# A change to a kernel

A Trainium2 kernel in raw Bass. Each change is traced through the code before it is run; then its result is given, and at the end why.

## The inputs

From the reference program:

~~~python
D_MODEL = 1024
BATCH = 1
SEQ = 512
DEPTH = 1
N_META = 16
ATT_HEADS = 8
ATT_HEAD_DIM = D_MODEL // 16
ATT_WIDTH = ATT_HEADS * ATT_HEAD_DIM
KV_LATENT = D_MODEL // 8
IDX_HEADS = 4
IDX_DIM = D_MODEL // 16
TOPK_MAX = 256
Q_BLOCK = 128
ML_HEADS = 4
ML_V_DIM = D_MODEL // 8
ML_QK_DIM = ML_V_DIM // 2
ML_WIDTH = ML_HEADS * ML_V_DIM
ML_CHUNK = 64
CONV_WIDTH = 4
GATE_SOFTCAP = 15.0
M_INIT = -1e30
D_FF = ((8 * D_MODEL // 3 + 255) // 256) * 256
LN_EPS = 1e-5
IN_SIZES = (ATT_WIDTH, KV_LATENT, IDX_HEADS * IDX_DIM, IDX_DIM, IDX_HEADS,
            2 * ML_HEADS * ML_QK_DIM, ML_WIDTH, ML_WIDTH, ML_HEADS, ML_HEADS)
D_IN = sum(IN_SIZES)
kernel_name = "hymba_dsa_mlstm_macaron_deepnorm"
_drawn_inputs = setup_inputs
def setup_inputs(seed: int = 0) -> dict:
    key = jax.random.key(seed)
    ks = jax.random.split(key, 24)
    beta = (8 * DEPTH) ** -0.25
    f32 = jnp.float32
    def nrm(k, shape, scale):
        return jax.random.normal(k, shape, f32) * scale
    return {
        "x": nrm(ks[0], (BATCH, SEQ, D_MODEL), 1.0),
        "meta_tokens": nrm(ks[1], (N_META, D_MODEL), 1.0),
        "ln1_g": 1.0 + nrm(ks[2], (DEPTH, D_MODEL), 0.02),
        "ln1_b": nrm(ks[3], (DEPTH, D_MODEL), 0.02),
        "ffn1_w_gate": nrm(ks[4], (DEPTH, D_MODEL, D_FF), D_MODEL ** -0.5),
        "ffn1_w_up": nrm(ks[5], (DEPTH, D_MODEL, D_FF), D_MODEL ** -0.5),
        "ffn1_w_down": nrm(ks[6], (DEPTH, D_FF, D_MODEL), D_FF ** -0.5 * beta),
        "w_in": nrm(ks[7], (DEPTH, D_MODEL, D_IN), D_MODEL ** -0.5),
        "w_uk": nrm(ks[8], (DEPTH, ATT_HEADS, ATT_HEAD_DIM, KV_LATENT), ATT_HEAD_DIM ** -0.5),
        "w_uv": nrm(ks[9], (DEPTH, ATT_HEADS, KV_LATENT, ATT_HEAD_DIM), KV_LATENT ** -0.5),
        "kv_norm_g": 1.0 + nrm(ks[10], (DEPTH, KV_LATENT), 0.02),
        "conv_w": nrm(ks[11], (DEPTH, CONV_WIDTH, 2 * ML_HEADS * ML_QK_DIM), CONV_WIDTH ** -0.5),
        "b_igate": nrm(ks[12], (DEPTH, ML_HEADS), 0.1),
        "b_fgate": jnp.linspace(3.0, 6.0, ML_HEADS, dtype=f32)[None, :] + nrm(ks[13], (DEPTH, ML_HEADS), 0.1),
        "ml_norm_g": 1.0 + nrm(ks[14], (DEPTH, ML_WIDTH), 0.02),
        "w_out": nrm(ks[15], (DEPTH, D_MODEL, D_MODEL), D_MODEL ** -0.5 * beta),
        "ln2_g": 1.0 + nrm(ks[16], (DEPTH, D_MODEL), 0.02),
        "ln2_b": nrm(ks[17], (DEPTH, D_MODEL), 0.02),
        "ffn2_w_gate": nrm(ks[18], (DEPTH, D_MODEL, D_FF), D_MODEL ** -0.5),
        "ffn2_w_up": nrm(ks[19], (DEPTH, D_MODEL, D_FF), D_MODEL ** -0.5),
        "ffn2_w_down": nrm(ks[20], (DEPTH, D_FF, D_MODEL), D_FF ** -0.5 * beta),
        "ln3_g": 1.0 + nrm(ks[21], (DEPTH, D_MODEL), 0.02),
        "ln3_b": nrm(ks[22], (DEPTH, D_MODEL), 0.02),
    }
def setup_inputs(seed=0):
    import zlib
    import numpy as np
    out = dict(_drawn_inputs(seed))
    spreads = {}
    factors = {'kv_norm_g': 8.0,
     'b_igate': 64.0,
     'ml_norm_g': 44.838,
     'ln2_g': 2.832,
     'ln2_b': 2.835,
     'ln3_g': 7.568,
     'ln3_b': 7.78}
    for name, (base, spread) in spreads.items():
        noise = np.random.default_rng([zlib.crc32(name.encode()), seed]).standard_normal(out[name].shape)
        drawn = base * np.exp(spread * noise) if base else spread * noise
        out[name] = __import__('jax').numpy.asarray(drawn.astype(out[name].dtype))
    for name, factor in factors.items():
        out[name] = (out[name] * factor).astype(out[name].dtype)
    return out
~~~

## The kernel

This version passes the check below. Parts that the changes do not touch are left out, as marked.

~~~python
from contextlib import ExitStack
import numpy as np
import concourse.bass as bass
from concourse import mybir
F32 = mybir.dt.float32
F32R = mybir.dt.float32r
ALU = mybir.AluOpType
ACT = mybir.ActivationFunctionType
AX = mybir.AxisListType
P = 128
D = 1024
KT = D // P
N_META = 16
SEQ = 512
T = N_META + SEQ
# ... lines 16 to 27 left out
ATT_SCALE = ATT_D ** -0.5
K_SCALE = 64 ** -0.5
START = [0] + [N_META + P * j for j in range(4)]
ROWS = [N_META] + [P] * 4
NT = len(START)
END = [s + r for s, r in zip(START, ROWS)]
# ... lines 34 to 36 left out
UW = 2048
HALF_W = UW // 2
# ... lines 39 to 41 left out
FFN_UNITS = FT + 2 * KT
MIX_UNITS = 14
UNIT0 = {0: 0, 2: FFN_UNITS + MIX_UNITS}
MIX0 = FFN_UNITS
N_PROJ = 10
LATE_UNITS = {1: 12, 3: 13, 5: 14}
GROUPS = 2 * (NT - 1)
VW = ML_DV + 2
V_G = [0, 16]
V_B = [8, 24]
# ... lines 52 to 57 stand in the diff
def build(nc, a, out):
    ctx = ExitStack()
    with ctx:
        def sb(name, shape, dt=F32, scope=ctx):
            return scope.enter_context(nc.sbuf_tensor(name, shape, dt))
        def sem(name):
            return ctx.enter_context(nc.semaphore(name))
        ps = ctx.enter_context(nc.psum_tensor("ps", [P, 8, 512], F32))
# ... lines 66 to 68 left out
        wraw = sb("wraw", [P, 2, UW])
        whi = sb("whi", [P, 2, UW], F32R)
        wlo = sb("wlo", [P, 2, UW], F32R)
        sil = sb("sil", [P, 2, T])
# ... lines 73 to 75 left out
        vec = sb("vec", [P, NV])
# ... lines 77 to 80 left out
        def flat(v, p):
            return v if p == 0 else v[:, N_META:T]
# ... lines 83 to 90 left out
        def part(v, p, e):
            return v[:, e * HT:(e + 1) * HT] if p == 0 else v[:, N_META + e * HALF_SEQ:N_META + (e + 1) * HALF_SEQ]
        def part_bank(b, p, e):
            return ps[:, b + e, 0:(HT, HALF_SEQ)[p]]
        def parts(v, p):
            return halves(v) if p == 0 else halves(v[:, N_META:T])
        def part_banks(b, p):
            return ps[:, b:b + 2, 0:(HT, HALF_SEQ)[p]]
        split_scope = ExitStack()
        xh = sb("xh", [P, KT, T], F32R, split_scope)
        xl = sb("xl", [P, KT, T], F32R, split_scope)
# ... lines 102 to 140 left out
        bst3 = sil[:, 0, 0:4 * KT * 6].rearrange("p (j n) -> p j n", j=4)
        mv3 = sil[:, 0, 192:200].rearrange("p (j n) -> p j n", j=4)
        sd3, rstd3 = sil[:, 0, 200:204], sil[:, 0, 204:208]
# ... lines 144 to 157 left out
        kw = sil[:, :, :].rearrange("p e t -> p (e t)")[:, 0:1024].rearrange("p (i f) -> p i f", i=4)
        e_arg, k_arg = sil[0:4, 0, :], sil[0:4, 1, :]
# ... lines 160 to 183 left out
        gate0_lo = sem("gate0_lo")
        w_hi = sem("w_hi")
        w_lo = sem("w_lo")
        w_used = sem("w_used")
        F = []
        for p in range(3):
            names = ["gate_done", "silu_done", "mul_done", "hh_done", "hl_done"] if p != 1 else []
# ... lines 191 to 197 stand in the diff
        par_in = sem("par_in")
        pad_ready = sem("pad_ready")
        idx_done = sem("idx_done")
        relu_done = sem("relu_done")
        acc_done = sem("acc_done")
        idx_masked = sem("idx_masked")
        keep_ready = sem("keep_ready")
# ... lines 205 to 277 left out
        def filled(eng, use):
            if use % 2 == 0:
                eng.wait_ge(half_done, use // 2 + 1)
            else:
                eng.wait_ge(w_used, MIX0 + use // 2 + 1)
# ... lines 283 to 288 left out
        def slot3(t, s, n):
            return t[:, s, 0:(UW // n if n != P else UW // P) * n].rearrange("p (k n) -> p k n", n=n)
        @block.sync
        def _(sp):
# ... lines 293 to 298 left out
            def slot_free(u, first):
                if not first:
                    sp.wait_ge(w_lo, u - 1)
# ... lines 302 to 340 left out
            def mixer():
                for n in range(MIX_UNITS):
                    u = MIX0 + n
# ... lines 344 to 346 left out
                    if n == 1:
# ... lines 348 to 350 left out
                        continue
                    if n == 3:
                        load_mixer_params()
                    if n < N_PROJ:
                        c0 = {0: C_QI, 2: C_QA, 3: C_QA + 256, 4: C_QK, 5: C_QK + 256, 6: C_V, 7: C_V + 256,
                              8: C_O, 9: C_O + 256}[n]
                        src = w_in[:, :, c0:c0 + 256]
                    else:
                        src = w_out[:, :, (n - N_PROJ) * 256:(n - N_PROJ + 1) * 256]
                    for k0 in (0, 4):
                        sp.dma_start(dst[:, k0:k0 + 4, :], src[:, k0:k0 + 4, :]).then_inc(raw_in[s], 16)
# ... lines 362 to 384 left out
        def _(pool):
# ... lines 386 to 395 left out
            def x_lo(k, hi_sem, n, done, p):
                pool.wait_ge(hi_sem, n)
                pool.tensor_tensor(flat(xl[:, k, :], p), flat(x[:, k, :], p), flat(xh[:, k, :], p).bitcast(F32), ALU.subtract)\
                    .then_inc(done, 1)
            def sums(p):
                s = F[p]
# ... lines 402 to 410 left out
                zs, ss = flat(zsum, p), flat(ssum, p)
                def add(m, sq_slot, n):
                    pool.wait_ge(s["z_done"], n)
                    pool.tensor_tensor(zs, zs, flat(x[:, m, :], p), ALU.add).then_inc(s["zsum_done"], 1)
                    pool.wait_ge(s["sq_done"], n)
                    pool.tensor_tensor(ss, ss, flat(sil[:, sq_slot, :], p), ALU.add).then_inc(s["sums_done"], 1)
                    pool.wait_ge(s["zsum_done"], n)
                    pool.wait_ge(s["sums_done"], n + 2)
                if p != 1:
                    with pool.Fori(0, KT // 2 - 1) as i:
                        for e in range(2):
                            add(2 * i + e, e, 2 * i + (e + 1))
                    add(KT - 2, 0, KT - 1)
                    return
# ... lines 425 to 431 stand in the diff
                pool.wait_ge(w_hi, u + 1)
                pool.tensor_tensor(wlo[:, u % 2, :], wraw[:, u % 2, :], whi[:, u % 2, :].bitcast(F32), ALU.subtract)\
                    .then_inc(w_lo, 1)
            def mixer():
                pool.wait_ge(w_used, FFN_UNITS)
                pool.memset(up[:, :, 0:CONV - 1], 0.0).then_inc(pad_ready, 1)
                link(pool.memset(sel, 0.0))
# ... lines 439 to 441 left out
                link(pool.memset(selp, 0.0))
                pool.affine_select(out=selp.rearrange("p (c e n) -> p c e n", c=2, e=2),
                                   in_=selp.rearrange("p (c e n) -> p c e n", c=2, e=2),
                                   compare_op=ALU.not_equal, fill=1.0, base=0, pattern=[[-2, 2], [-1, 2], [0, 64]],
                                   channel_multiplier=1).then_inc(pad_ready, 1)
                pool.memset(v1[:, :, :, ML_DV:VW], 1.0).then_inc(pad_ready, 1)
                link(pool.memset(keep8[:, :, :], TAKEN))
# ... lines 449 to 458 stand in the diff
                    pool.affine_select(out=d, in_=d, compare_op=ALU.is_ge, fill=-MASKED if j == 1 else MASKED, base=0,
                                       pattern=[[-1, P]], channel_multiplier=1).then_inc(idx_masked, 1)
                def causal_mask(j):
                    pool.wait_ge(bias_ready, j)
                    d = sc[:, SC_OFF[j] + START[j]:SC_OFF[j] + END[j]]
                    pool.affine_select(out=d, in_=d, compare_op=ALU.is_ge, fill=UNPICKED, base=0,
                                       pattern=[[-1, P]], channel_multiplier=1).then_inc(mask_ready, 1)
# ... lines 466 to 470 left out
                pool.wait_ge(w_lo, MIX0 + 6)
                mix_lo(6)
                causal_mask(1)
                mix_lo(7)
# ... lines 475 to 477 left out
                mix_lo(8)
                decay_mask(2)
                decay_mask(3)
                mix_lo(9)
                causal_mask(3)
                mix_lo(N_PROJ)
                causal_mask(NT - 1)
                for h in range(ML_H):
                    pool.wait_ge(yml_hi, h + 1)
                    pool.tensor_tensor(xl[:, 4 + h, N_META:T], yml(h), xh[:, 4 + h, N_META:T].bitcast(F32),
                                       ALU.subtract)\
                        .then_inc(yml_lo, 1)
                mix_lo(N_PROJ + 1)
# ... lines 491 to 498 left out
        def _(act):
# ... lines 500 to 509 left out
            def input_hi():
                for k in range(KT):
# ... lines 512 to 514 left out
                    if k == KT // 2:
                        act.wait_ge(raw_in[0], 32)
                        act.activation(whi[:, 0, HALF_W:UW], wraw[:, 0, HALF_W:UW], ACT.Copy).then_inc(w_hi, 1)
                    if k == KT - 2:
                        hi(1, 1, UW, False, first=True)
                    act.wait_ge(x_copied, k + 1)
                    act.activation(xh[:, k, :], x[:, k, :], ACT.Copy).then_inc(xin_hi, 1)
            def ffn(p):
                s, u0, late = F[p], UNIT0[p], p > 0
                def hidden(f, e, first):
# ... lines 525 to 527 left out
                    act.activation(cols(sil[:, e, :], p), bank(4 * e, p), ACT.Silu).then_inc(s["silu_done"], 1)
                    act.wait_ge(s["mul_done"], f + 1)
                    act.activation(flat(hh[:, f, :], p), flat(ht[:, e, :], p), ACT.Copy).then_inc(s["hh_done"], 1)
                hidden(0, 0, True)
                hi(u0 + 2, 0, UW, late)
                hidden(1, 1, True)
                with act.Fori(1, FT // 2 - 1) as i:
                    for e in range(2):
                        hi(2 * i + (u0 + 1 + e), 1 - e, UW, late)
                        hidden(2 * i + e, e, False)
                hi(u0 + FT - 1, 1, UW, late)
# ... lines 539 to 557 left out
            def last_rows(t):
# ... lines 559 to 562 left out
                act.activation(sd3[:, 2 * t:2 * t + 2], mv3[:, 2 * t:2 * t + 2, 1], ACT.Sqrt).then_inc(sd3_done, 1)
# ... lines 564 to 567 left out
            def square(p, m, e):
                s = F[p]
                act.wait_ge(s["z_done"], m + 1)
                act.wait_ge(s["sums_done"], m + 1)
                act.activation(flat(sil[:, e, :], p), flat(x[:, m, :], p), ACT.Square).then_inc(s["sq_done"], 1)
            def norm(p):
                s = F[p]
                for e in range(2):
                    act.wait_ge(s["z_done"], KT + e)
                    act.wait_ge(s["sums_done"], KT)
                    act.activation(part(sil[:, 1, :], p, e), part(x[:, KT - 1, :], p, e), ACT.Square).then_inc(s["sq_done"], 1)
# ... lines 579 to 585 stand in the diff
                for k in range(KT):
                    act.wait_ge(s["norm_done"], k + 1)
                    if k == 0:
# ... lines 589 to 596 stand in the diff
            def mixer():
                for c in range(2):
                    proj_out(c, ps[:, 2 * c, :], qi[:, c, N_META:T])
# ... lines 600 to 606 stand in the diff
                act.wait_ge(c_ms, 1)
                act.activation(crms[:, 1, :], crms[:, 0, :], ACT.Sqrt).then_inc(c_sd, 1)
                for c in range(2):
                    act.wait_ge(ki_turned, c + 1)
                    r = slice(64 * c, 64 * c + 64)
                    act.activation(kit[r, 0:END[3]], ps[r, 4 + 2 * c, 0:END[3]], ACT.Copy)
                    act.activation(kit[r, END[3]:T], ps[r, 5 + 2 * c, 0:P], ACT.Copy).then_inc(ki_ready, 1)
                proj_out(4, ps[:, 0, :], qa[:, 0, N_META:T])
                for k in range(4 * (NT - 1)):
# ... lines 616 to 619 left out
                    src = keys(ROWS[j], END[j], 4 + 2 * (k % 2))
                    dst = like_keys(sil[0:ROWS[j], k % 2, 0:END[j]], END[j])
                    act.activation(dst, src, ACT.Relu).then_inc(relu_done, 1)
                act.wait_ge(gate_in, 1)
                link(act.activation(gate[:, :, :], gate[:, :, :], ACT.Tanh, scale=1.0 / SOFTCAP))
                link(act.activation(gate2[:, :, :], gate[:, :, 4:8], ACT.Exp, scale=-SOFTCAP))
                act.activation(gate2[:, :, :], gate2[:, :, :], ACT.Ln, bias=1.0).then_inc(gate_act, 1)
# ... lines 627 to 630 left out
                hi(MIX0 + 4, 0, UW, False)
                for c in range(2):
                    proj_out(6 + c, ps[:, 2 * c, :], qa[:, 2 + c, N_META:T])
                hi(MIX0 + 5, 1, UW, True)
                act.wait_ge(pad_ready, 1)
                def qk_out(n):
                    for c in range(2):
                        proj_out(2 * n + c, pair(2 * c), halves(up[:, 2 * (n - 4) + c, CONV - 1:CONV - 1 + T]))
                    hi(MIX0 + n + 2, n % 2, UW, True)
                def v_out(n, part):
                    h0 = 2 * (n - 6)
                    if part == 0:
                        proj_out(2 * n, ps[:, 0:2, :].rearrange("p b (j h v) -> p (b j) h v", j=2, h=2),
                                 v1[:, 0:4, h0:h0 + 2, 0:ML_DV])
                    else:
                        proj_out(2 * n + 1, ps[:, 2, 0:256].rearrange("p (h v) -> p h v", h=2),
                                 v1[:, 4, h0:h0 + 2, 0:ML_DV])
                        hi(MIX0 + n + 2, n % 2, UW, True)
# ... lines 649 to 653 left out
                def decays(h):
                    act.wait_ge(nm_spread, h + 1)
                    for j in range(1, NT):
                        act.activation(wts[:, j - 1, place[h], :], ps[:, 5 + h % 2, (j - 1) * P:j * P], ACT.Relu,
                                       bias=tok[:, j, h:h + 1], scale=-1.0).then_inc(arg_done, 1)
                    act.wait_ge(arg_done, 4 * (h + 1))
                    act.activation(wts[:, :, place[h], :], wts[:, :, place[h], :], ACT.Exp, scale=-1.0).then_inc(exp_done, 1)
# ... lines 661 to 668 left out
                act.activation(tok[:, :, 0:4], tt[:, :, 0:4], ACT.Copy, scale=-1.0).then_inc(tok_ready, 1)
# ... lines 670 to 687 left out
                hi(MIX0 + 10, 0, UW, True)
# ... lines 689 to 699 left out
                for m in range(KT - 1):
                    square(1, m, m % 2)
                    if m in LATE_UNITS:
                        hi(MIX0 + LATE_UNITS[m], LATE_UNITS[m] % 2, UW, True)
            def mlstm_sd():
                act.wait_ge(ml_var, 1)
                act.activation(mls[:, 0, :], mls[:, 0, :], ACT.Sqrt).then_inc(ml_sd, 1)
            def mlstm_hi(h):
                act.wait_ge(yml_ready, h + 1)
                act.activation(xh[:, 4 + h, N_META:T], yml(h), ACT.Copy).then_inc(yml_hi, 1)
            def attention():
                def exps(G, qs):
                    j, g = 1 + G // 2, G % 2
                    n = END[j]
                    for q in qs:
# ... lines 715 to 721 left out
                        act.activation(pbuf[G % 2][:, q, 0:n], sil[:, k % 2, 0:n], ACT.Exp,
                                       bias=nmax[:, j, h:h + 1], scale=ATT_SCALE,
# ... lines 724 to 734 left out
                for G in range(GROUPS + 1):
                    for half in range(2):
# ... lines 737 to 744 left out
                        if (G, half) == (2, 1):
                            hi(MIX0 + 11, 1, UW, True)
# ... lines 747 to 759 left out
            def att_hi(j):
                act.wait_ge(yt_turned, j)
                act.activation(xh[:, 0:4, START[j]:END[j]], ps[:, 2, :].rearrange("p (c r) -> p c r", c=4),
# ... lines 763 to 772 left out
        def _(pe):
            def split_product(s, col, k, b, first, last, data, p=0, passes=(0, 1, 2)):
                w_h, w_l = whi[:, s, col:col + P], wlo[:, s, col:col + P]
                a_h, a_l = data
                for n, (w, v) in enumerate(((w_h, a_h), (w_l, a_h), (w_h, a_l))):
                    if n in passes:
# ... lines 779 to 781 left out
            X = (xh, xl)
# ... lines 783 to 787 left out
                    pe.wait_ge(rows_in[k // 4], 16 * 2)
                for j in range(NT):
                    dst = ps[:, b, START[j]:END[j]] if j < 4 else ps[:, b + 1, 0:P]
                    tp = pe.transpose(dst, xin[0:ROWS[j], j, k * P:(k + 1) * P], ident[0:ROWS[j], 0:ROWS[j]])
                tp.then_inc(x_turned, 1)
            def ffn(p):
                s, u0 = F[p], UNIT0[p]
                x_hi, x_ready = (xin_hi, x_split) if p == 0 else (F[1]["hi_done"], F[1]["split_done"])
# ... lines 796 to 802 stand in the diff
                                    mm.then_inc(w_used if m else s["gate_done"], 1)
                if p == 0:
                    pe.wait_ge(const_ready, 2)
                    keep_warm(WARM_START)
                    for k in range(4):
                        turn(k)
                    pe.wait_ge(gate0_lo, 1)
                    first_unit(range(4), (0,))
                    pe.wait_ge(w_lo, 1)
# ... lines 812 to 821 left out
                else:
                    pe.wait_ge(w_lo, u0 + 1)
                    first_unit(range(KT), (0, 1))
                def gate_up(f, u, e):
                    pe.wait_ge(w_lo, u + 1)
# ... lines 827 to 836 left out
                def down(m, b, u):
                    for half in range(2):
                        pe.wait_ge(w_lo, u + (half + 1))
# ... lines 840 to 872 left out
            def first_down_by_tokens(u):
                for e, half, k0, k1 in ((0, 0, 0, HALF_FT), (1, 0, 0, 4), (0, 1, 0, HALF_FT), (1, 0, 4, HALF_FT),
                                        (1, 1, 0, HALF_FT)):
                    pe.wait_ge(w_lo, u + (half + 1))
                    for k in range(k0, k1):
                        kk = half * HALF_FT + k
                        w_h, w_l = whi[:, half, k * P:(k + 1) * P], wlo[:, half, k * P:(k + 1) * P]
                        a_h, a_l = part(hh[:, kk, :], 0, e), part(hl[:, kk, :], 0, e)
                        dst = part_bank(2, 0, e)
# ... lines 882 to 886 left out
                    if (e, half) == (0, 1):
                        mm.then_inc(F[0]["part_done"], 1)
                    elif e == 1 and k1 == HALF_FT:
                        mm.then_inc(w_used, 1)
            def last_out_by_tokens():
                s = (MIX0 + MIX_UNITS - 1) % 2
                for e in range(2):
                    tokens = slice(N_META + e * HALF_SEQ, N_META + (e + 1) * HALF_SEQ)
                    for k in range(KT):
                        w_h, w_l = whi[:, s, k * 256 + P:(k + 1) * 256], wlo[:, s, k * 256 + P:(k + 1) * 256]
                        dst = part_bank(0, 1, e)
                        pe.matmul(dst, w_h, xh[:, k, tokens], start=(k == 0), stop=False)
                        pe.matmul(dst, w_l, xh[:, k, tokens], start=False, stop=False)
                        mm = pe.matmul(dst, w_h, xl[:, k, tokens], start=False, stop=(k == KT - 1))
                        if (e, k) == (1, 4):
                            stats(1, 0)
                    mm.then_inc(w_used if e else F[1]["part_done"], 1)
            def down_by_tokens(u, turn_z):
                s = F[2]
# ... lines 906 to 911 left out
                for t in range(2):
                    t0 = N_META + t * HALF_SEQ
                    for half in range(2):
                        pe.wait_ge(w_lo, u + (half + 1))
# ... lines 916 to 934 left out
            def stats(p, e):
                s = F[p]
# ... lines 937 to 939 left out
                for b, v in ((4, zsum), (6, ssum)):
                    pe.matmul(part_bank(b, p, e), mean_w[:, :], part(v, p, e), start=True, stop=False)
                    done, last = ("z_done", x[:, KT - 1, :]) if b == 4 else ("sq_done", sil[:, 1, :])
                    pe.wait_ge(s[done], KT + e)
                    pe.matmul(part_bank(b, p, e), mean_w[:, :], part(last, p, e), start=False, stop=True)\
                        .then_inc(s["stats_done"], 1)
            def by_feature(n, use, mc, p=0):
                u = MIX0 + n
# ... lines 948 to 950 left out
            def by_token(dst, j, w_h, w_l):
                for k in range(KT):
                    t0 = START[j]
                    v_h, v_l = xh[:, k, t0:t0 + P], xl[:, k, t0:t0 + P]
                    for n, (v, w) in enumerate(((v_h, w_h(k)), (v_l, w_h(k)), (v_h, w_l(k)))):
                        mm = pe.matmul(dst, v, w, start=(k == 0 and n == 0), stop=(k == KT - 1 and n == 2))
                return mm
            def bank_pair_free(use):
                if use >= 2:
                    pe.wait_ge(proj_evac, use - 1)
            def unit(n, p=0):
                pe.wait_ge(w_lo, MIX0 + n + 1)
# ... lines 963 to 976 stand in the diff
            def mixer():
                s = MIX0 % 2
# ... lines 979 to 990 stand in the diff
                for k in range(4):
                    q_a0(k)
                pe.wait_ge(proj_evac, 4)
                for c in range(2):
                    for j in range(NT):
                        b, o = (4 + 2 * c, START[j]) if j < 4 else (5 + 2 * c, 0)
                        c0 = S_KI - 64 * c
# ... lines 998 to 1004 left out
                for k in range(4 * (NT - 1)):
# ... lines 1006 to 1015 left out
                    if k % 2 == 1:
                        kk = k // 2
                        mm = split_product((MIX0 + 2) % 2, kk * 256 + P, kk, 2, kk == 0, kk == KT - 1, X, 1)
                mm.then_inc(w_used, 1)
                pe.wait_ge(w_lo, MIX0 + 4)
# ... lines 1021 to 1029 left out
                def turn_rows(src, b):
                    for j in range(NT):
                        dst = ps[0:4, b, START[j]:END[j]] if j < 4 else ps[0:4, b + 1, 0:P]
                        mm = pe.transpose(dst, src[0:ROWS[j], j, 0:4], ident[0:ROWS[j], 0:ROWS[j]])
# ... lines 1034 to 1041 left out
                for j in range(NT):
                    for c, src in ((0, ig_row), (4, b_row), (8, k_arg)):
                        mm = pe.transpose(ps[:, 6, 12 * j + c:12 * j + c + 4], src[:, START[j]:START[j] + P], ident[0:4, 0:4])
# ... lines 1045 to 1053 left out
                unit_v(6)
# ... lines 1055 to 1057 left out
                unit_v(7)
# ... lines 1059 to 1075 left out
                for n in range(N_PROJ, MIX_UNITS):
                    for c in range(2):
                        if (n, c) == (MIX_UNITS - 1, 1):
                            last_out_by_tokens()
                            continue
# ... lines 1081 to 1086 left out
            def out_product(n, c, ks, first):
                m = 2 * (n - N_PROJ) + c
                s = (MIX0 + n) % 2
                if first:
                    pe.wait_ge(w_lo, MIX0 + n + 1)
                    if m >= 4:
                        pe.wait_ge(F[1]["z_done"], m - 3)
# ... lines 1094 to 1097 left out
            def o_half(use, k0=0, k1=KT):
                n, c = 8 + (use - 16) // 2, use % 2
                if k0 == 0:
                    pe.wait_ge(w_lo, MIX0 + n + 1)
                    bank_pair_free(use)
                for k in range(k0, k1):
                    mm = split_product((MIX0 + n) % 2, k * 256 + c * P, k, 2 * c, k == 0, k == KT - 1, X, 1)
# ... lines 1105 to 1263 left out
        def _(dve):
# ... lines 1265 to 1269 left out
            def lo(u, s, width):
                dve.wait_ge(w_hi, u + 1)
                dve.tensor_tensor(wlo[:, s, 0:width], wraw[:, s, 0:width], whi[:, s, 0:width].bitcast(F32), ALU.subtract)\
                    .then_inc(w_lo, 1)
            def inputs():
                for k in range(KT):
                    b = 4 + 2 * (k % 2)
                    if k in (3, 4):
                        w = slice(0, HALF_W) if k == 3 else slice(HALF_W, UW)
                        dve.wait_ge(gate0_hi if k == 3 else w_hi, 1)
                        dve.tensor_tensor(wlo[:, 0, w], wraw[:, 0, w], whi[:, 0, w].bitcast(F32), ALU.subtract)\
                            .then_inc(gate0_lo if k == 3 else w_lo, 1)
# ... lines 1282 to 1284 left out
            def residual(p, m, b, c):
# ... lines 1286 to 1292 left out
                dve.scalar_tensor_tensor(ht[:, b // 2, N_META:T] if p == 2 else z, bank(b, p), c, z, ALU.mult, ALU.add)\
                    .then_inc(F[p]["z_done"], 1)
            def ffn(p):
                s, u0 = F[p], UNIT0[p]
                def hidden(f, e):
                    dve.wait_ge(w_used, f + (u0 + 1))
                    dve.wait_ge(s["silu_done"], f + 1)
                    dve.tensor_tensor(cols(ht[:, e, :], p), bank(4 * e + 2, p), cols(sil[:, e, :], p), ALU.mult)\
                        .then_inc(s["mul_done"], 1)
                    dve.wait_ge(s["hh_done"], f + 1)
                    dve.tensor_tensor(flat(hl[:, f, :], p), flat(ht[:, e, :], p), flat(hh[:, f, :], p).bitcast(F32), ALU.subtract)\
                        .then_inc(s["hl_done"], 1)
                if p == 0:
                    lo(u0 + 1, 1, UW)
                hidden(0, 0)
                lo(u0 + 2, 0, UW)
                hidden(1, 1)
                with dve.Fori(1, FT // 2 - 1) as i:
                    for e in range(2):
                        lo(2 * i + (u0 + 1 + e), 1 - e, UW)
                        hidden(2 * i + e, e)
                lo(u0 + FT - 1, 1, UW)
                hidden(FT - 2, 0)
                lo(u0 + FT, 0, DOWN_W)
                hidden(FT - 1, 1)
                lo(u0 + FT + 1, 1, DOWN_W)
                lo(u0 + FT + 2, 0, DOWN_W)
                for m in range(2):
# ... lines 1321 to 1323 left out
                    lo(2 * m + (u0 + FT + 3), 1, DOWN_W)
                    lo(2 * m + (u0 + FT + 4), 0, DOWN_W)
                if p == 0:
                    dve.wait_ge(vec_turned, 1)
                    dve.tensor_copy(vec[:, :], ps[:, 7, 0:NV]).then_inc(vec_ready, 1)
                with dve.Fori(1, KT // 2 - 1) as i:
                    for e in range(2):
# ... lines 1331 to 1334 left out
                        lo(2 * m + (u0 + FT + 3), 1, DOWN_W)
                        lo(2 * m + (u0 + FT + 4), 0, DOWN_W)
# ... lines 1337 to 1339 left out
                lo(u0 + FT + 15, 1, DOWN_W)
# ... lines 1341 to 1346 left out
            def norm_rows():
                def last_residual(t):
                    if t == 0:
                        dve.wait_ge(F[2]["gate_done"], FT + 1)
# ... lines 1351 to 1354 left out
                    dve.scalar_tensor_tensor(ht[:, 1, w], ps[:, 2 + t, 0:HALF_SEQ], 0.5 / ALPHA, x[:, KT - 1, w],
                                             ALU.mult, ALU.add).then_inc(F[2]["z_done"], 1)
                def variance(t):
# ... lines 1358 to 1365 left out
                    dve.tensor_scalar(v, v, EPS / ALPHA ** 2, None, ALU.add).then_inc(var3_done, 1)
# ... lines 1367 to 1369 left out
                def centre(q):
                    v = half_row(zrow, q)
                    dve.scalar_tensor_tensor(v, v, mv3[:, q // 2, 0:1], gb[:, 0, (q % 2) * 512:(q % 2 + 1) * 512],
                                             ALU.subtract, ALU.mult).then_inc(centred, 1)
                def finish(q):
                    dve.wait_ge(centred, q + 1)
                    v = half_row(zrow, q)
                    dve.scalar_tensor_tensor(v, v, rstd3[:, q // 2:q // 2 + 1], gb[:, 1, (q % 2) * 512:(q % 2 + 1) * 512],
                                             ALU.mult, ALU.add).then_inc(out_dve, 1)
# ... lines 1379 to 1398 left out
            def norm(p):
                s = F[p]
                eps = EPS / ALPHA ** 2
                n_sub = [0]
                def last_residual(e):
                    if e == 0:
                        dve.wait_ge(s["part_done"], 1)
                    else:
                        dve.wait_ge(w_used, MIX0 if p == 0 else MIX0 + MIX_UNITS)
                    z = part(x[:, KT - 1, :], p, e)
# ... lines 1409 to 1418 stand in the diff
                    dve.wait_ge(s["sd_done"], e + 1)
                    dve.reciprocal(part_bank(6, p, e), part(sil[:, 1, :], p, e)).then_inc(s["rstd_done"], 1)
                def centre(z, mean):
                    dve.tensor_tensor(z, z, mean, ALU.subtract).then_inc(s["sub_done"], 1)
                    n_sub[0] += 1
                def scale(z, rstd):
                    dve.wait_ge(s["sub_done"], n_sub[0])
                    return dve.tensor_tensor(z, z, rstd, ALU.mult)
                def half_centres(e):
                    for k in range(early):
                        centre(part(x[:, k, :], p, e), part_bank(4, p, e))
                def half_scales(e):
                    dve.wait_ge(s["rstd_done"], e + 1)
                    for k in range(early):
                        ins = scale(part(x[:, k, :], p, e), part_bank(6, p, e))
                        if e == 1:
                            ins.then_inc(s["norm_done"], 1)
                early = 3 if p == 0 else 1
                last_residual(0)
                variance(0)
                half_centres(0)
                if p == 1:
                    last_residual(1)
                inverse(0)
# ... lines 1443 to 1449 stand in the diff
                half_scales(1)
                centre(parts(x[:, early, :], p), part_banks(4, p))
                for k in range(early, KT):
                    n = n_sub[0]
                    if k + 1 < KT:
# ... lines 1455 to 1461 stand in the diff
                dve.wait_ge(par_in, 16 * 5)
                dve.tensor_tensor(gate[:, :, :], cs[:, :, S_IF:S_IF + 8], bg[:, :].unsqueeze(1).broadcast_to([P, NT, 8]), ALU.add)\
                    .then_inc(gate_in, 1)
                sq = qk_flat[:, 0:NT * LAT].rearrange("p (j c) -> p j c", j=NT)
# ... lines 1466 to 1471 stand in the diff
                link(dve.tensor_tensor(cmat, cmat, crms[:, 0, :].unsqueeze(2).broadcast_to([P, NT, LAT]), ALU.mult))
                dve.tensor_tensor(cmat, cmat, kvg[:, :].unsqueeze(1).broadcast_to([P, NT, LAT]), ALU.mult).then_inc(c_ready, 1)
                for k in range(4 * (NT - 1)):
                    j, h = 1 + k // 4, k % 4
                    dst = sc[:, SC_OFF[j]:SC_OFF[j] + END[j]]
                    dve.wait_ge(relu_done, k + 1)
                    src = sil[:, k % 2, 0:END[j]]
                    if h == 0:
                        dve.tensor_scalar(dst, src, wi[:, j, 0:1], None, ALU.mult).then_inc(acc_done, 1)
                    else:
                        dve.wait_ge(acc_done, k)
                        dve.scalar_tensor_tensor(dst, src, wi[:, j, h:h + 1], dst, ALU.mult, ALU.add).then_inc(acc_done, 1)
            def drop_lowest():
                w = sc[:, SC_OFF[1]:SC_OFF[1] + END[1]]
                back = sil[:, 0, 0:END[1]]
                dve.wait_ge(idx_masked, 1)
                dve.wait_ge(keep_ready, 1)
                link(dve.tensor_scalar(back, w[:, ::-1], -1.0, None, ALU.mult))
# ... lines 1490 to 1493 left out
                dve.tensor_scalar(w, back[:, ::-1], (MASKED + TAKEN) / 2, UNPICKED, ALU.is_lt, ALU.mult).then_inc(bias_ready, 1)
            def select(j, r0=0, r1=TOPK // 8):
# ... lines 1496 to 1500 left out
                if r1 == TOPK // 8:
                    dve.tensor_scalar(w, w, (MASKED + TAKEN) / 2, UNPICKED, ALU.is_gt, ALU.mult).then_inc(bias_ready, 1)
            def gate_rows():
                link(dve.memset(m_row, 0.0))
                def fetch(row, b, c):
                    dve.tensor_scalar(row[:, 0:END[3]], ps[0:4, b, 0:END[3]], c, None, ALU.mult)
                    return dve.tensor_scalar(row[:, END[3]:T], ps[0:4, b + 1, 0:P], c, None, ALU.mult)
# ... lines 1508 to 1511 left out
                dve.wait_ge(w_lo, MIX0 + 4)
                lo(MIX0 + 4, 0, UW)
                link(dve.tensor_tensor_scan(b_row, lf_row, m_row, 0.0, ALU.add, ALU.add))
                link(dve.tensor_tensor(ig_row, ig_row, b_row, ALU.subtract))
                link(dve.tensor_tensor_scan(m_row, ig_row, ig_row, -1.0e30, ALU.max, ALU.max))
                link(dve.tensor_scalar(lf_row, m_row, -1.0, None, ALU.mult))
                for j in range(1, NT):
                    dve.tensor_scalar(e_arg[:, START[j]:END[j]], lf_row[:, START[j]:END[j]], m_row[:, START[j] - 1:START[j]],
                                      None, ALU.add)
                for j in range(NT):
                    dve.tensor_scalar(k_arg[:, START[j]:END[j]], ig_row[:, START[j]:END[j]], lf_row[:, END[j] - 1:END[j]],
                                      None, ALU.add)
                dve.scalar_tensor_tensor(b_row, b_row, -1.0, m_row, ALU.mult, ALU.subtract).then_inc(row_ready, 1)
            def convolve(tiles):
                for c in tiles:
                    dve.wait_ge(proj_evac, 8 + c + 1)
                    for t in range(CONV):
                        tap = vec[:, V_CONV + 4 * t + c:V_CONV + 4 * t + c + 1]
                        src = up[:, c, t:t + T]
                        if t == 0:
                            ins = dve.tensor_scalar(qk[:, c, :], src, tap, None, ALU.mult)
                        else:
                            ins = dve.scalar_tensor_tensor(qk[:, c, :], src, tap, qk[:, c, :], ALU.mult, ALU.add)
# ... lines 1535 to 1537 left out
            def decayed_queries():
                dve.wait_ge(esp_ready, 2)
                for c in range(2):
                    dve.wait_ge(qk_ready, c + 1)
                    dve.tensor_tensor(qs[:, c, :], qk[:, c, N_META:T], esp[:, c, :], ALU.mult).then_inc(qs_ready, 1)
            def decayed_keys():
                for i in range(4):
# ... lines 1545 to 1547 left out
                    dve.scalar_tensor_tensor(kw[0:R, i, :].rearrange("p (h d) -> p h d", h=ML_H),
                                             kt.rearrange("p (h d) -> p h d", h=ML_H), K_SCALE,
                                             tok[0:R, i, 8:12].unsqueeze(2).broadcast_to([R, ML_H, 64]),
                                             ALU.mult, ALU.mult).then_inc(kw_ready, 1)
            def states():
# ... lines 1553 to 1555 left out
                for j in range(1, 4):
                    for c in range(2):
                        b, o = (4 + 3 * c, j * VW) if j < 3 else (3, c * VW)
                        e = END[j] - 1 - N_META
                        ins = dve.scalar_tensor_tensor(st[:, j, c, :], st[:, j - 1, c, :], esp[:, c, e:e + 1],
                                                       ps[:, b, o:o + VW], ALU.mult, ALU.add)
# ... lines 1562 to 1564 left out
            def mlstm():
                def weights(j):
# ... lines 1567 to 1570 left out
                    dve.scalar_tensor_tensor(d, ps[:, 5:7, 0:2 * P], K_SCALE, d, ALU.mult, ALU.mult).then_inc(wt_ready, 1)
# ... lines 1572 to 1575 left out
            def mlstm_norm():
# ... lines 1577 to 1589 left out
                link(dve.scalar_tensor_tensor(hj(mls[:, 0, :]), den, -1.0, den, ALU.mult, ALU.max))
                link(dve.tensor_tensor(hj(mls[:, 0, :]), hj(mls[:, 0, :]), em, ALU.max))
                link(dve.reciprocal(mls[:, 1, :], mls[:, 0, :]))
                link(dve.tensor_tensor(mls[:, 0, :], mls[:, 1, :], mls[:, 1, :], ALU.mult))
                link(dve.tensor_tensor(mls[:, 0, :], mls[:, 0, :], mv[:, :, 1], ALU.mult))
                dve.tensor_scalar(mls[:, 0, :], mls[:, 0, :], EPS, None, ALU.add).then_inc(ml_var, 1)
                dve.wait_ge(ml_sd, 1)
                link(dve.reciprocal(mls[:, 2, :], mls[:, 0, :]))
                link(dve.tensor_tensor(mls[:, 2, :], mls[:, 2, :], mls[:, 1, :], ALU.mult))
            def normed_mlstm(heads):
                for h in heads:
                    for j in range(4):
                        q = h * 4 + j
                        v = nums[:, h, j, 0:ML_DV]
                        ins = dve.tensor_scalar(v, v, mv[:, q, 0:1], mls[:, 2, q:q + 1], ALU.subtract, ALU.mult)
                    ins.then_inc(hn_ready, 1)
            def gated_mlstm(heads):
                for h in heads:
                    dve.wait_ge(hn_turned, h + 1)
                    g = vec[:, V_MLG + h:V_MLG + h + 1]
                    dve.scalar_tensor_tensor(yml(h), ps[:, h, :], g, sg[:, h, N_META:T], ALU.mult, ALU.mult)\
                        .then_inc(yml_ready, 1)
            def attention():
                def masked(k):
# ... lines 1614 to 1620 left out
                    dst, msk = (like_keys(v, n) for v in (sil[:, k % 2, 0:n], sc[:, SC_OFF[j]:SC_OFF[j] + n]))
                    dve.tensor_tensor_reduce(dst, keys(P, n, 4 + 2 * (k % 2)), msk, 1.0, -3.0e38, ALU.add, ALU.max,
                                             smax[:, j, h:h + 1]).then_inc(s_masked, 1)
                    dve.wait_ge(s_masked, k + 1)
                    dve.tensor_scalar(nmax[:, j, h:h + 1], smax[:, j, h:h + 1], -ATT_SCALE, None, ALU.mult)\
                        .then_inc(nmax_ready, 1)
                def normalise(j):
# ... lines 1628 to 1632 left out
                    dve.tensor_tensor(yatt.rearrange("p (h d) -> p h d", h=ATT_H),
                                      ps[:, 2, :].rearrange("p (h d) -> p h d", h=ATT_H),
                                      rinv[:, j, :].unsqueeze(2).broadcast_to([P, ATT_H, ATT_D]), ALU.mult).then_inc(y_ready, 1)
                def att_lo(j):
                    dve.wait_ge(ya_hi, j)
                    dve.tensor_tensor(xl[:, 0:4, START[j]:END[j]], ps[:, 2, :].rearrange("p (c r) -> p c r", c=4),
                                      xh[:, 0:4, START[j]:END[j]].bitcast(F32), ALU.subtract).then_inc(ya_lo, 1)
# ... lines 1640 to 1663 left out
                                copy_even(G - 1, (0, 1))
                    if G >= 1:
                        copy_even(G - 1, range(2, last_tile + 1))
                        if late is not None:
                            att_lo(late)
                        late = last_tile if (G - 1) % 2 else None
                normalise(late)
                att_lo(late)
            inputs()
            ffn(0)
            norm(0)
            lo(MIX0 + 1, 1, UW)
            index_scores()
            drop_lowest()
            gate_rows()
            lo(MIX0 + 5, 1, UW)
            select(2)
            convolve((0, 1))
            select(3, 0, 6)
            convolve((2, 3))
            decayed_queries()
# ... lines 1685 to 1690 left out
            for m in range(KT - 1):
                residual(1, m, 4 + m % 4, 1.0 / ALPHA)
                if m in LATE_UNITS:
                    lo(MIX0 + LATE_UNITS[m], LATE_UNITS[m] % 2, UW)
            norm(1)
            lo(UNIT0[2] + 1, 1, UW)
# ... lines 1697 to 1714 left out
~~~

## The check

Each version is built for the chip and then run in the instruction-level simulator with its race detector on. The run must end, and the outputs must be finite and agree with the reference within bounds. A version can fail by a data race, a semaphore race, a deadlock, NaN or inf, wrong values, a read of memory that it has not written, or a refusal by the build. The simulator fills memory that was never written with NaN and refuses most reads of bytes that still belong to an earlier tile.

## Change 1, to the kernel above

~~~diff
--- before.py
+++ after.py
@@ -52,6 +52,7 @@
 V_MLG, V_CONV = 32, 36
 NV = V_CONV + CONV * 4
 WARM_START, WARM_NORM = 10, 32
+OWN_LO = 2
 MASKED, TAKEN, UNPICKED = -2.0e38, -3.0e38, -1.0e30
 ABSENT = 3.2e38
 DROPS = END[1] - TOPK
@@ -191,7 +192,7 @@
             names += ["z_done"]
             if p != 2:
                 names += ["sq_done", "sums_done", "zsum_done", "stats_done", "mu2_done", "var_done", "varc_done",
-                          "sd_done", "rstd_done", "sub_done", "norm_done", "hi_done", "aff_done", "split_done", "part_done"]
+                          "sd_done", "rstd_done", "sub_done", "norm_done", "hi_done", "aff_done", "split_done", "part_done", "own_done"]
             F.append({n: sem(f"{n}{p}") for n in names})
         half_done = sem("half_done")
         proj_evac = sem("proj_evac")
@@ -425,7 +426,7 @@
                 for m in range(KT - 1):
                     add(m, m % 2, m + 1)
             def norm_lo(p):
-                for k in range(KT):
+                for k in range(KT - OWN_LO):
                     x_lo(k, F[p]["aff_done"], k + 1, F[p]["split_done"], p)
             def mix_lo(n):
                 u = MIX0 + n
@@ -449,10 +450,10 @@
                 pool.affine_select(out=keep8[:, :, :], in_=keep8[:, :, :], compare_op=ALU.is_ge, fill=ABSENT,
                                    base=DROPS - P, pattern=[[-8, 2], [-1, 8]], channel_multiplier=1)\
                     .then_inc(keep_ready, 1)
+                mix_lo(0)
                 norm_lo(0)
                 pool.wait_ge(w_lo, MIX0 + 2)
                 mix_lo(2)
-                mix_lo(3)
                 for j in range(1, NT):
                     pool.wait_ge(acc_done, 4 * j)
                     d = sc[:, SC_OFF[j] + START[j]:SC_OFF[j] + END[j]]
@@ -579,7 +580,7 @@
                     act.wait_ge(s["stats_done"], 2 * e + 1)
                     act.activation(part(sil[:, 0, :], p, e), part_bank(4, p, e), ACT.Square).then_inc(s["mu2_done"], 1)
                     act.wait_ge(s["varc_done"], e + 1)
-                    act.activation(part(sil[:, 1, :], p, e), part(sil[:, 0, :], p, e), ACT.Sqrt).then_inc(s["sd_done"], 1)
+                    act.activation(part(sil[:, 1, :], p, e), part_bank(6, p, e), ACT.Sqrt).then_inc(s["sd_done"], 1)
                     if p == 0 and e == 0:
                         hi(MIX0, 0, UW, False)
                 hi(MIX0 + 1 if p == 0 else UNIT0[2] + 1, 1, UW, True)
@@ -589,8 +590,15 @@
                         act.wait_ge(vec_ready, 1)
                     g, b = vec[:, V_G[p] + k:V_G[p] + k + 1], vec[:, V_B[p] + k:V_B[p] + k + 1]
                     xk = flat(x[:, k, :], p)
-                    act.activation(flat(xh[:, k, :], p), xk, ACT.Identity, bias=b, scale=g).then_inc(s["hi_done"], 1)
-                    act.activation(xk, xk, ACT.Identity, bias=b, scale=g).then_inc(s["aff_done"], 1)
+                    if k < KT - OWN_LO:
+                        act.activation(flat(xh[:, k, :], p), xk, ACT.Identity, bias=b, scale=g).then_inc(s["hi_done"], 1)
+                        act.activation(xk, xk, ACT.Identity, bias=b, scale=g).then_inc(s["aff_done"], 1)
+                    else:
+                        act.activation(flat(xh[:, k, :], p), xk, ACT.Identity, bias=b).then_inc(s["hi_done"], 1)
+                for k in range(KT - OWN_LO, KT):
+                    act.wait_ge(s["own_done"], k - (KT - OWN_LO) + 1)
+                    xk = flat(x[:, k, :], p)
+                    act.activation(xk, xk, ACT.Identity, bias=vec[:, V_B[p] + k:V_B[p] + k + 1]).then_inc(s["aff_done"], 1)
             def proj_out(n, src, dst, func=ACT.Copy):
                 filled(act, n)
                 act.activation(dst, src, func).then_inc(proj_evac, 1)
@@ -600,7 +608,7 @@
                 hi(MIX0 + 2, 0, UW, False)
                 for n, (j0, j1) in ((2, (0, 4)), (3, (4, 5))):
                     filled(act, n)
-                    src = ps[:, 0:2, :] if n == 2 else ps[:, 2, 0:256]
+                    src = ps[:, 4:6, :] if n == 2 else ps[:, 6, 0:256]
                     dst = cs[:, j0:j1, :].rearrange("p j n -> p (j n)")
                     act.activation(halves(dst) if n == 2 else dst, src, ACT.Copy).then_inc(proj_evac, 1)
                 hi(MIX0 + 3, 1, UW, True)
@@ -796,7 +804,10 @@
                 def first_unit(ks, ms):
                     for k in ks:
                         for passes, done in (((0, 1), x_hi), ((2,), x_ready)):
-                            pe.wait_ge(done, k + 1)
+                            if p == 2 and passes == (2,) and k >= KT - OWN_LO:
+                                pe.wait_ge(F[1]["own_done"], k - (KT - OWN_LO) + 1)
+                            else:
+                                pe.wait_ge(done, k + 1)
                             for m in ms:
                                 mm = split_product(0, m * KT * P + k * P, k, 2 * m, k == 0, k == KT - 1, X, p, passes)
                                 if k == KT - 1 and passes == (2,):
@@ -963,14 +974,14 @@
                 for c in range(2):
                     bank_pair_free(2 * n + c)
                     by_feature(n, 2 * n + c, c, p)
-            def unit_v(n):
+            def unit_v(n, b0=0):
                 u = MIX0 + n
                 s = u % 2
                 pe.wait_ge(w_lo, u + 1)
                 for j in range(NT):
-                    if j in (0, 4):
+                    if b0 == 0 and j in (0, 4):
                         bank_pair_free(2 * n + j // 4)
-                    mm = by_token(ps[:, j // 2, (j % 2) * 256:(j % 2) * 256 + 256], j,
+                    mm = by_token(ps[:, b0 + j // 2, (j % 2) * 256:(j % 2) * 256 + 256], j,
                                   lambda k: whi[:, s, k * 256:(k + 1) * 256], lambda k: wlo[:, s, k * 256:(k + 1) * 256])
                     if j >= 3:
                         mm.then_inc(half_done if j == 3 else w_used, 1)
@@ -979,12 +990,15 @@
                 pe.wait_ge(w_lo, MIX0 + 1)
                 for k in range(KT):
                     for passes, done in (((0, 1), "hi_done"), ((2,), "split_done")):
-                        pe.wait_ge(F[0][done], k + 1)
+                        if passes == (2,) and k >= KT - OWN_LO:
+                            pe.wait_ge(F[0]["own_done"], k - (KT - OWN_LO) + 1)
+                        else:
+                            pe.wait_ge(F[0][done], k + 1)
                         for c in range(2):
                             mm = split_product(s, k * 256 + c * P, k, 2 * c, k == 0, k == KT - 1, X, 1, passes)
                             if k == KT - 1 and passes == (2,):
                                 mm.then_inc(w_used if c else half_done, 1)
-                unit_v(1)
+                unit_v(1, 4)
                 pe.wait_ge(w_lo, MIX0 + 3)
                 bank_pair_free(4)
                 q_a0 = lambda k: split_product((MIX0 + 2) % 2, k * 256, k, 0, k == 0, k == KT - 1, X, 1)
@@ -1409,10 +1423,10 @@
                     dve.scalar_tensor_tensor(z, part_bank(2 if p == 0 else 0, p, e), 0.5 / ALPHA if p == 0 else 1.0 / ALPHA, z,
                                              ALU.mult, ALU.add).then_inc(s["z_done"], 1)
                 def variance(e):
-                    var = part(sil[:, 0, :], p, e)
+                    var = part_bank(6, p, e)
                     dve.wait_ge(s["stats_done"], 2 * e + 2)
                     dve.wait_ge(s["mu2_done"], e + 1)
-                    dve.tensor_tensor(var, part_bank(6, p, e), var, ALU.subtract).then_inc(s["var_done"], 1)
+                    dve.tensor_tensor(var, var, part(sil[:, 0, :], p, e), ALU.subtract).then_inc(s["var_done"], 1)
                     dve.wait_ge(s["var_done"], e + 1)
                     dve.tensor_scalar(var, var, eps, eps, ALU.add, ALU.max).then_inc(s["varc_done"], 1)
                 def inverse(e):
@@ -1443,7 +1457,6 @@
                 half_scales(0)
                 if p == 0:
                     last_residual(1)
-                    lo(MIX0, 0, UW)
                 variance(1)
                 half_centres(1)
                 inverse(1)
@@ -1455,7 +1468,16 @@
                         centre(parts(x[:, k + 1, :], p), part_banks(4, p))
                     dve.wait_ge(s["sub_done"], n)
                     z = parts(x[:, k, :], p)
-                    dve.tensor_tensor(z, z, part_banks(6, p), ALU.mult).then_inc(s["norm_done"], 1)
+                    if k < KT - OWN_LO:
+                        dve.tensor_tensor(z, z, part_banks(6, p), ALU.mult).then_inc(s["norm_done"], 1)
+                        continue
+                    g = vec[:, V_G[p] + k:V_G[p] + k + 1]
+                    dve.scalar_tensor_tensor(z, z, g, part_banks(6, p), ALU.mult, ALU.mult).then_inc(s["norm_done"], 1)
+                for q in range(KT - OWN_LO, KT):
+                    b = vec[:, V_B[p] + q:V_B[p] + q + 1]
+                    dve.wait_ge(s["hi_done"], q + 1)
+                    dve.scalar_tensor_tensor(flat(xl[:, q, :], p), flat(x[:, q, :], p), b,
+                                             flat(xh[:, q, :], p).bitcast(F32), ALU.add, ALU.subtract)                        .then_inc(s["own_done"], 1)
             def index_scores():
                 dve.wait_ge(proj_evac, 4)
                 link(dve.tensor_scalar(wi[:, :, :], cs[:, :, S_WI:S_WI + 4], IDX_SCALE, None, ALU.mult))
@@ -1466,6 +1488,8 @@
                 link(dve.tensor_tensor(sq, cmat, cmat, ALU.mult))
                 link(dve.tensor_reduce(crms[:, 0, :], sq, AX.X, ALU.add))
                 dve.tensor_scalar(crms[:, 0, :], crms[:, 0, :], 1.0 / LAT, EPS, ALU.mult, ALU.add).then_inc(c_ms, 1)
+                dve.wait_ge(w_lo, MIX0 + 3)
+                lo(MIX0 + 3, 1, UW)
                 dve.wait_ge(c_sd, 1)
                 dve.wait_ge(ki_turned, 2)
                 link(dve.reciprocal(crms[:, 0, :], crms[:, 1, :]))
~~~

### Trace

1. The hunks, in order.
   - `OWN_LO = 2` is new, and `F[0]` and `F[1]` gain a semaphore `own_done`.
   - Pool: `norm_lo` covers k = 0..5. `mix_lo(0)` is added before `norm_lo(0)` (wlo slot `MIX0 % 2` = 0, semaphore `w_lo`), and `mix_lo(3)` is removed.
   - Scalar: the `Sqrt` reads `part_bank(6, p, e)`. For k = 6, 7, `xh` is written with a bias only, and a second loop adds the bias to x after `own_done`. The evacuation of unit 1 reads banks 4 to 6.
   - Tensor: waits on `own_done` replace `split_done` for k = 6, 7, in ffn(2) and in mixer unit 0. `unit_v(1, 4)` writes banks 4 to 6.
   - Vector: the variance is held in bank 6+e. `lo(MIX0, 0, UW)` is removed. For k = 6, 7 the gain is folded in and `xl` is written. `dve.wait_ge(w_lo, MIX0 + 3)` and `lo(MIX0 + 3, 1, UW)` are added in `index_scores`.

2. Variance in PSUM. The matmul for `ssum` lands in `part_bank(6, p, e)` and increments `stats_done` to 2e+2. VectorE waits for it, waits for `mu2_done`, and writes `var` in place, with one PSUM input and one SBUF input. The Trainium skill's PSUM page allows one PSUM tensor input and 4-byte writes, and `ps` is F32 by default. The second VectorE op waits `var_done`, the Sqrt waits `varc_done`, and the reciprocal waits `sd_done` before it overwrites the bank. Half 1 uses bank 7, not bank 6, so its matmul does not meet half 0's accesses. This closes.

3. The arithmetic for k = 6, 7. The `scalar_tensor_tensor` gives z = (z·g)·rstd, with z in SBUF and rstd in PSUM. Then `xh` = round(z + b), and `xl` = (z + b) − xh, from `ALU.add, ALU.subtract`. Last, x becomes z + b. The old form was g·z + b, so the values agree apart from rounding. `vec` was copied by VectorE in ffn(0), well ahead: many self-waits (`var_done`, `sub_done`) on later instructions of that engine precede the new read of g.

4. Can the two loops deadlock? For k = 6 the chain is `norm_done` 7, then `hi_done` 7, then VectorE's `own_done` 1. ScalarE issues all eight `hi_done` before its first wait on `own_done`. VectorE issues all eight `norm_done` before its first wait on `hi_done` 7. There is no cycle. ScalarE writes x[6] only after `own_done` 1, which follows VectorE's read of it, and x[7] after `own_done` 2.

5. Who else uses `xl[:, 6:8]`? In norm(1), the earlier readers are the matmuls of the output projection. VectorE waits for `w_used` at `MIX0 + MIX_UNITS` in `last_residual(1)`, ahead of the write. In norm(0), the wait for `w_used` at MIX0 plays that part. The TensorE reads for k = 6, 7 wait `own_done` 1 and 2. Later units follow those waits on the same queue. This closes. Pool still increments `split_done` six times, and the printed waits ask for at most 6. Lines 840 to 872 and 1286 to 1292 are left out and cannot be judged.

6. Banks 4 to 6 in `unit_v(1, 4)`. j = 0..3 fill banks 4 and 5, and j = 4 fills bank 6. Could VectorE still be reading mean or rstd there? TensorE has passed `own_done` 2. That needs `hi_done` 8, which needs `norm_done` 8, the last read of `part_banks(6, 0)`; the last centre read of banks 4 and 5 came earlier. ScalarE's Square and Sqrt reads precede its hi copies. The evacuation reads `ps[:, 4:6, :]` after `half_done` 2 and `ps[:, 6, 0:256]` after `w_used` MIX0+2. The key transposes into banks 4 to 7 wait `proj_evac` 4. Skipping `bank_pair_free` is harmless.

7. The order of the increments on `w_lo`. The printed consumers read it as a count in unit order: `pe.wait_ge(w_lo, MIX0 + 1)` before unit 0, and `sp.wait_ge(w_lo, u - 1)` before raw slot u % 2 is refilled. Before the change, VectorE issued `lo(MIX0)` and then `lo(MIX0 + 1)`, one queue. Now Pool makes increment MIX0+1, and VectorE makes the next one with `lo(MIX0 + 1, 1, UW)` after `norm(0)`. What orders them?

8. VectorE's side. `lo` holds only `dve.wait_ge(w_hi, u + 1)`, here `w_hi` ≥ MIX0+2, given by ScalarE's `hi(MIX0 + 1, 1, UW, True)`. Ahead of it in `norm(0)` the last wait is `hi_done` 8, also ScalarE's. The waits printed in ScalarE's norm are `z_done`, `sums_done`, `stats_done`, `varc_done`, `norm_done`, `vec_ready` and `own_done`. Of these, only `sums_done` comes from Pool, and it precedes the `mix_lo(0)` call. The refill of slot 1 for MIX0+1 waits `w_lo` ≥ MIX0, already met by the FFN units. The body of `hi` is left out; the printed counts show no use of unit 0's low part there.

9. Pool's side. `mix_lo(0)` waits `w_hi` ≥ MIX0+1, then subtracts a 2048-wide slot. Its completion shows in `w_lo` and, through Pool's later work, in `split_done`. `split_done` is read by TensorE, and nothing printed carries that to VectorE before `lo(MIX0 + 1)`. So the two increments are unordered. If Pool is slow, `w_lo` reaches MIX0+1 by VectorE's unit 1. TensorE then passes `pe.wait_ge(w_lo, MIX0 + 1)` while `wlo[:, 0]` is unfinished, and the sync engine may refill `wraw[:, 0]` under Pool's read.

10. Is that wait otherwise protected? TensorE's first product of unit 0 waits `hi_done` 1, then uses `wlo` in pass 1, before any `split_done`. Nothing there names Pool. Other handovers inside the mixer have a guard: `pool.wait_ge(w_lo, MIX0 + 2)` before `mix_lo(2)`, `dve.wait_ge(w_lo, MIX0 + 3)` before the new `lo(MIX0 + 3)`, and `pool.wait_ge(w_lo, MIX0 + 6)`. The handover from Pool's unit 0 to VectorE's unit 1 has none.

11. The handover into Pool's unit 0. Pool has passed `w_used` ≥ FFN_UNITS, so TensorE has consumed every FFN unit, each after its `w_lo`. That side closes.

12. The new `lo(MIX0 + 3)`. ScalarE issues `hi(MIX0 + 3)` before its wait on `c_ms`, and it needs only unit 1 consumed. Pool's `mix_lo(2)` needs `w_hi` MIX0+3 from before that. VectorE's wait for MIX0+3 is then met, and `c_sd` follows `c_ms`, which VectorE issued earlier. No cycle.

13. Weighing. The arithmetic, the banks and the new waits hold. The fault is the unordered pair of increments on `w_lo`. On ordinary timing Pool's unit 0 finishes far ahead of VectorE's unit 1, so the values would likely be right. A race detector looks at order, though, and the wait for MIX0+1 can be met by either engine's increment. A data race on `wlo` slot 0 or `wraw` slot 0 is the consequence and ranks second. The forecast is a semaphore race on `w_lo`, with the unseen body of `hi` as the main doubt.

Verdict before the run: it fails with a semaphore race (chance of passing: 14 in 100).

### Result

The version failed with a semaphore race.

~~~text
SemaphoreRace: DVE (I-5418) increments semaphore 116:w_lo from 39 to 40 and is not ordered after SP (I-143)'s wait for it >= 39, which can be met by Pool (I-374) (incremented it to 39) and also by this update: on hardware the wait may pass after either.
~~~

## Trying a fix

Step 9 found it: 39 is MIX0 + 1. Pool's mix_lo(0) raises w_lo to 39, VectorE's lo(MIX0 + 1) to 40, and SP waits for 39. VectorE needs a wait for 39 before its increment; one there protects TensorE's wait too.

~~~diff
--- before.py
+++ after.py
@@ -1697,4 +1697,5 @@
             ffn(0)
             norm(0)
+            dve.wait_ge(w_lo, MIX0 + 1)
             lo(MIX0 + 1, 1, UW)
             index_scores()
~~~

With the wait, VectorE's increment to 40 follows Pool's to 39, so every wait for 39 is met by Pool's alone. Pool's mix_lo(0) needs w_used at FFN_UNITS and w_hi at MIX0 + 1, neither of which needs VectorE's unit 1, so no cycle appears. Later handovers already have guards. The remaining risk is a hidden fault in left-out lines, such as a residual that waits for more than six increments of split_done. Chance of passing: 82 in 100.

The patched version passed the check.

The pass confirms that the added wait orders the two increments; the patched version was not run on a chip. It cures the fault and keeps the whole change. It gives up one overlap: VectorE's split of unit MIX0 + 1 can no longer run beside Pool's split of unit MIX0. The printed code shows no other handover to mend. The forecast's risk about `split_done` was a guess at left-out lines, and it did not come about.

## Why change 1 failed

For a wait for at least a count, an increment that the wait did not count is safe when it is ordered after the wait, or after the increments that the wait counted. The patch supplies the second order. Before the change, `lo(MIX0, 0, UW)` stood ahead on VectorE's own queue and supplied it.

A chip could be harmed too: SP could overwrite `wraw[:, 0]` under Pool's read, or TensorE could use an unfinished `wlo[:, 0]` (not run).

The trace in hindsight. The forecast of the trace was right, and steps 7 to 10 decided it. Step 9 puts TensorE's wait first and SP's refill second; the message names SP's wait.

One slip: step 2 says "`ps` is F32 by default", but the code passes `F32` to `psum_tensor` explicitly.

Step 8 left the body of `hi` open; the result settles that nothing in it orders the pair. Steps 5 and 12 also touched left-out lines. Step 11 holds: the patched version adds no wait ahead of `mix_lo(0)` and passes. That pass clears the bank reuse and the `own_done` waits for the simulator only.

To carry over. When one of several consecutive increments of a shared counting semaphore moves to another engine, check each handover in both directions: for each wait for the count before it, the next increment must be ordered, directly or through other work, after that wait or after the increments that the wait counted.
